# A change to a kernel

A Trainium2 kernel in Tile for eight cores. Each change is traced through the code before it is run; then its result is given, and at the end why.

## The inputs

From the reference program:

~~~python
D_MODEL = 1024
BATCH = 1
SEQ = 2048
DEPTH = 1
DEC_BATCH = 1
DEC_SEQ = 1024
PAST_LEN = 128
CONV_WIDTH = 512
CONV_KERNEL = 31
N_HEADS = 4
HEAD_DIM = 64
V_DIM = 2 * HEAD_DIM
ATTN_WIDTH = N_HEADS * V_DIM
QK_WIDTH = N_HEADS * 2 * HEAD_DIM
ROPE_THETA = 10000.0
Q_BLOCK = 128
ALPHA = (2.0 * DEPTH) ** 0.25
BETA = (8.0 * DEPTH) ** -0.25
LN_EPS = 1e-5
SPLIT_SIZES = (CONV_WIDTH, CONV_WIDTH, CONV_WIDTH,
               QK_WIDTH, QK_WIDTH, ATTN_WIDTH,
               ATTN_WIDTH,
               D_MODEL, D_MODEL)
IN_WIDTH = sum(SPLIT_SIZES)
SPLIT_POINTS = tuple(int(v) for v in np.cumsum(SPLIT_SIZES)[:-1])
kernel_name = "hybrid_conformer_diffattn_encoder"
_first_inputs = setup_float32
_narrow_inputs = setup_float32
~~~

The reference program's inputs, by name, type and shape, before any split over the cores:

~~~text
x_prompt: bfloat16 [1, 2048, 1024]
x_sample: bfloat16 [1, 1024, 1024]
w_in: bfloat16 [1, 1024, 5632]
b_in: bfloat16 [1, 5632]
conv_dw: bfloat16 [1, 31, 512]
conv_dw_b: bfloat16 [1, 512]
conv_ln_g: bfloat16 [1, 512]
conv_ln_b: bfloat16 [1, 512]
w_conv_proj: bfloat16 [1, 512, 1024]
b_conv_proj: bfloat16 [1, 1024]
lam_q1: bfloat16 [1, 64]
lam_k1: bfloat16 [1, 64]
lam_q2: bfloat16 [1, 64]
lam_k2: bfloat16 [1, 64]
subln_g: bfloat16 [1, 128]
w_attn_o: bfloat16 [1, 512, 1024]
w_out: bfloat16 [1, 1024, 1024]
b_out: bfloat16 [1, 1024]
ln_g: bfloat16 [1, 1024]
ln_b: bfloat16 [1, 1024]
~~~

## The kernel

This version passes the check below.

~~~python
import ml_dtypes
import numpy as np
import concourse.bass as bass
from concourse import mybir
from concourse.libnrt import PhysicalAddress, get_dma_mask_from_physical
from concourse.libnrt_rust import logical_to_physical_core_id
BF = mybir.dt.bfloat16
F32 = mybir.dt.float32
I32 = mybir.dt.int32
AF = mybir.ActivationFunctionType
ALU = mybir.AluOpType
X = mybir.AxisListType.X
NC = 8
SEQ, DSEQ, D = 2048, 1024, 1024
SP, SS = SEQ // NC, DSEQ // NC
T = SP + SS
HALO = 15
TH = T + 4 * HALO
TAPS = 31
CW = SP + 2 * HALO + SS + 2 * HALO
CN = CW - 2 * HALO
ALPHA = 2.0 ** 0.25
LAM_INIT = 0.2
EPS = 1e-5
OSC = 2.0 ** -20
OCLAMP = 3.0e19 * OSC
SSQ_MAX = 3.4028234663852886e38 * OSC * OSC
GROUPS = [list(range(8))]
C_GA, C_GB, C_CG, C_Q, C_K, C_V, C_AG, C_MC, C_MA = 0, 512, 1024, 1536, 2048, 2560, 3072, 3584, 4608
B_DWB, B_LNG, B_LNB, B_CP, B_SUB = 44, 48, 52, 56, 64
KS = 4 * SS
V1 = 4 * 129
VP = 2 * V1 + 4
ARMS = 512
NPE = 24
SAFE = 64.0 * 60.0 * 60.0
def input_shard_spec():
    return {}
def _tables():
    bf = ml_dtypes.bfloat16
    inv = 1.0 / np.power(10000.0, np.arange(0, 64, 2, dtype=np.float32) / 64.0)
    inv128 = np.tile(inv, 4)
    tab = np.zeros((NC, 128, 2 * T + 64), dtype=np.float32)
    for r in range(NC):
        pos = np.concatenate([r * SP + np.arange(SP), r * SS + np.arange(SS)]).astype(np.float32)
        ang = inv128[:, None] * pos[None, :]
        tab[r, :, 0:T] = np.cos(ang)
        tab[r, :, T:2 * T] = np.sin(ang)
        tab[r, :, 2 * T:2 * T + 60] = 1.0
        if r == 0:
            tab[r, :, 2 * T:2 * T + 15] = 0.0
            tab[r, :, 2 * T + 30:2 * T + 45] = 0.0
        if r == NC - 1:
            tab[r, :, 2 * T + 15:2 * T + 30] = 0.0
            tab[r, :, 2 * T + 45:2 * T + 60] = 0.0
    cst = np.zeros((128, 4, 128), dtype=np.float32)
    cst[:, 0, :] = np.eye(128)
    for p in range(128):
        c, d = divmod(p, 64)
        if d < 32:
            cst[c * 64 + d + 32, 1, p] = -1.0
        else:
            cst[c * 64 + d - 32, 1, p] = 1.0
    cst[0:64, 2, 0:64] = 1.0
    cst[64:128, 2, 64:128] = 1.0
    cst[:, 3, :] = 1.0 / 512.0
    return tab.astype(bf), cst.astype(bf)
def kernel(tc, ins, outs):
    nc = tc.nc
    tab_np, cst_np = _tables()
    tab_d = nc.inline_tensor(tab_np, name="pos_tables")
    cst_d = nc.inline_tensor(cst_np, name="const_mats")
    pid = nc.sync.partition_id()
    w_in = ins["w_in"][0]
    import contextlib
    with contextlib.ExitStack() as st:
        st.enter_context(tc.manual_schedule())
        def sbp(name, bufs=1):
            return st.enter_context(tc.sbuf_pool(name=name, bufs=bufs))
        cp = sbp("cp")
        wp = sbp("wp", 4)
        ep = sbp("ep", 4)
        tp = sbp("tp", 2)
        sp_ = sbp("small", 4)
        pg = st.enter_context(tc.psum_pool(name="pg", bufs=2))
        pss = st.enter_context(tc.psum_pool(name="pss", bufs=2))
        pso = st.enter_context(tc.psum_pool(name="pso", bufs=2))
        mode = [0, "gosgos"]
        def gt(dt=F32, n=512):
            k = mode[1][mode[0] % len(mode[1])]
            mode[0] += 1
            if k == "o":
                return pso.tile([128, n], dt, name="o")
            if k == "s":
                w = pss.tile([128, 2 * n], dt, name="s")
                return w[:, 0:n]
            return pg.tile([128, n], dt, name="g")
        xp, xs = ins["x_prompt"][0], ins["x_sample"][0]
        cst = cp.tile([128, 4, 128], BF, name="cst")
        nc.scalar.dma_start(out=cst[:], in_=cst_d[:])
        ident, perm, bones, omean = cst[:, 0, :], cst[:, 1, :], cst[:, 2, :], cst[:, 3, :]
        def wload(c0, q=None, parts=1):
            t = wp.tile([128, 8, 512], BF, name="w")
            src = w_in[:, c0:c0 + 512].rearrange("(a p) f -> p a f", p=128)
            n = 512 // parts
            for i in range(parts):
                (q or nc.sync).dma_start(out=t[:, :, i * n:(i + 1) * n], in_=src[:, :, i * n:(i + 1) * n])
            return t
        w_gb = wp.tile([128, 8, 512], BF, name="w")
        gsrc = w_in[:, C_GB:C_GB + 512].rearrange("(a p) f -> p a f", p=128)
        xn = cp.tile([128, 3, D], BF, name="xn")
        xh = ep.tile([128, D], BF, name="e")
        nc.scalar.dma_start(out=w_gb[:, 0:4, :], in_=gsrc[:, 0:4, :])
        nc.sync.dma_start(out=xn[:, 0, :], in_=xp[bass.ds(pid * SP, 128), :])
        nc.sync.dma_start(out=xn[:, 1, :], in_=xp[bass.ds(pid * SP + 128, 128), :])
        nc.sync.dma_start(out=xn[:, 2, :], in_=xs[bass.ds(pid * SS, 128), :])
        apid = nc.scalar.partition_id()
        nc.scalar.dma_start(out=xh[0:15, :], in_=xp[bass.ds((apid * SP + SEQ - HALO) % SEQ, HALO), :])
        nc.scalar.dma_start(out=xh[15:30, :], in_=xp[bass.ds((apid * SP + SP) % SEQ, HALO), :])
        nc.scalar.dma_start(out=xh[30:45, :], in_=xs[bass.ds((apid * SS + DSEQ - HALO) % DSEQ, HALO), :])
        nc.scalar.dma_start(out=xh[45:60, :], in_=xs[bass.ds((apid * SS + SS) % DSEQ, HALO), :])
        nc.sync.dma_start(out=w_gb[:, 4:8, :], in_=gsrc[:, 4:8, :])
        brow = cp.tile([128, 128], BF, name="brow")
        nc.vector.memset(brow[:], 0.0)
        def rowload(r0, ap, n):
            nc.gpsimd.dma_start(out=brow[r0:r0 + n, :], in_=ap.rearrange("(n p) -> n p", p=128))
        rowload(0, ins["b_in"][0], 44)
        rowload(B_DWB, ins["conv_dw_b"][0], 4)
        rowload(B_LNG, ins["conv_ln_g"][0], 4)
        rowload(B_LNB, ins["conv_ln_b"][0], 4)
        rowload(B_CP, ins["b_conv_proj"][0], 8)
        rowload(B_SUB, ins["subln_g"][0], 1)
        cdw = cp.tile([TAPS, 512], BF, name="cdw")
        nc.gpsimd.dma_start(out=cdw[:], in_=ins["conv_dw"][0])
        w_ga = wload(C_GA)
        tab = cp.tile([128, 2 * T + 64], BF, name="tab")
        nc.sync.dma_start(out=tab[:], in_=tab_d[bass.ds(pid, 1), :, :].rearrange("o p f -> p (o f)"))
        cosT, sinT, msk = tab[:, 0:T], tab[:, T:2 * T], tab[:, 2 * T:2 * T + 60]
        w_k = wload(C_K)
        w_v = wload(C_V)
        bcst = cp.tile([128, 512 + 3 * D], BF, name="bcst")
        nc.sync.dma_start(out=bcst[:, 0:512], in_=ins["b_in"][0, C_V:C_V + 512].partition_broadcast(128))
        lamv = cp.tile([128, 4, 64], BF, name="lamv")
        for i, n in enumerate(("lam_q1", "lam_k1", "lam_q2", "lam_k2")):
            nc.sync.dma_start(out=lamv[:, i, :], in_=ins[n][0].partition_broadcast(128))
        xT = cp.tile([128, 8, TH], BF, name="xT")
        for i in range(4):
            n = 128 if i < 3 else 60
            ps = gt(BF, 1024)
            for k in range(8):
                src = xn[:, i, k * 128:(k + 1) * 128] if i < 3 else xh[0:60, k * 128:(k + 1) * 128]
                nc.tensor.transpose(ps[:, k * 128:k * 128 + n], src, ident if i < 3 else cst[0:60, 0, 0:60])
            o, s = xT[:, :, i * 128:i * 128 + n], ps[:].rearrange("p (k t) -> p k t", k=8)[:, :, 0:n]
            nc.vector.tensor_copy(o[:, 0:4], s[:, 0:4])
            nc.scalar.copy(o[:, 4:8], s[:, 4:8])
        bT = cp.tile([128, 128], F32, name="bT")
        ps = gt(BF, 1024)
        nc.tensor.transpose(ps[:, 0:128], brow[:], ident)
        nc.vector.tensor_copy(bT[:], ps[:, 0:128])
        bTh = cp.tile([128, 128], F32, name="bTh")
        nc.vector.tensor_scalar(bTh[:], in0=bT[:], scalar1=0.5, scalar2=None, op0=ALU.mult)
        cw = cp.tile([128, 4, 32], F32, name="cw")
        ps = gt(BF, 1024)
        for a in range(4):
            nc.tensor.transpose(ps[:, a * 32:a * 32 + TAPS], cdw[:, a * 128:(a + 1) * 128], cst[0:TAPS, 0, 0:TAPS])
        nc.vector.tensor_copy(cw[:, :, 0:TAPS], ps[:, 0:128].rearrange("p (a t) -> p a t", a=4)[:, :, 0:TAPS])
        agsc = cp.tile([128, 1], F32, name="agsc")
        nc.vector.tensor_scalar(agsc[:], in0=bT[:, B_SUB:B_SUB + 1], scalar1=0.5 * (1.0 - LAM_INIT), scalar2=None, op0=ALU.mult)
        agb = cp.tile([128, 4], F32, name="agb")
        nc.vector.tensor_scalar(agb[:], in0=bT[:, C_AG // 128:C_AG // 128 + 4], scalar1=agsc[:], scalar2=None, op0=ALU.mult)
        cgb = cp.tile([128, 4], F32, name="cgb")
        nc.vector.tensor_scalar(cgb[:], in0=bT[:, C_CG // 128:C_CG // 128 + 4], scalar1=0.25, scalar2=None, op0=ALU.mult)
        mhalf = cp.tile([128, 1], F32, name="mhalf")
        nc.gpsimd.memset(mhalf[:], -0.5)
        def lam_setup():
            lp = sp_.tile([128, 2, 64], F32, name="lp", bufs=1)
            nc.vector.tensor_tensor(lp[:, 0, :], lamv[:, 0, :], lamv[:, 1, :], op=ALU.mult)
            nc.vector.tensor_tensor(lp[:, 1, :], lamv[:, 2, :], lamv[:, 3, :], op=ALU.mult)
            ls = sp_.tile([128, 2], F32, name="ls")
            nc.vector.tensor_reduce(ls[:], in_=lp[:], axis=X, op=ALU.add)
            le = sp_.tile([128, 2], F32, name="le")
            nc.scalar.activation(out=le[:], in_=ls[:], func=AF.Exp)
            nlam = cp.tile([128, 2], F32, name="nlam")
            nc.vector.memset(nlam[:, 0:1], OSC)
            nc.vector.tensor_scalar(nlam[:, 1:2], in0=le[:, 1:2], scalar1=le[:, 0:1], scalar2=-LAM_INIT, op0=ALU.subtract, op1=ALU.add)
            nc.vector.tensor_scalar(nlam[:, 1:2], in0=nlam[:, 1:2], scalar1=OSC, scalar2=None, op0=ALU.mult)
            return nlam
        def proj(wt, j, n):
            ps = gt()
            for k in range(8):
                nc.tensor.matmul(ps[:, 0:n], lhsT=wt[:, k, j * 128:(j + 1) * 128], rhs=xT[:, k, 0:n], start=k == 0, stop=k == 7)
            return ps
        def bcol(c0, j):
            return c0 // 128 + j
        u = cp.tile([128, 4, CW], BF, name="u")
        uh = cp.tile([128, 4, 60], BF, name="uh")
        def glu(a):
            ps = proj(w_gb, a, TH)
            tb = tp.tile([128, 512], F32, name="tb")
            i = bcol(C_GB, a)
            nc.scalar.activation(out=tb[:, 0:TH], in_=ps[:, 0:TH], func=AF.Tanh, scale=0.5, bias=bTh[:, i:i + 1])
            ps = proj(w_ga, a, TH)
            av = tp.tile([128, 512], F32, name="av")
            i = bcol(C_GA, a)
            nc.scalar.activation(out=av[:, 0:TH], in_=ps[:, 0:TH], func=AF.Identity, scale=0.5, bias=bTh[:, i:i + 1])
            nc.vector.scalar_tensor_tensor(u[:, a, 15:15 + SP], in0=tb[:, 0:SP], scalar=1.0, in1=av[:, 0:SP], op0=ALU.add, op1=ALU.mult)
            nc.vector.scalar_tensor_tensor(u[:, a, 301:301 + SS], in0=tb[:, SP:T], scalar=1.0, in1=av[:, SP:T], op0=ALU.add, op1=ALU.mult)
            nc.vector.scalar_tensor_tensor(uh[:, a, :], in0=tb[:, T:TH], scalar=1.0, in1=av[:, T:TH], op0=ALU.add, op1=ALU.mult)
            for j, o in enumerate((0, 15 + SP, 30 + SP, 45 + SP + SS)):
                nc.gpsimd.tensor_tensor(u[:, a, o:o + 15], uh[:, a, j * 15:j * 15 + 15], msk[:, j * 15:j * 15 + 15], op=ALU.mult)
        accs = [tp.tile([128, CN], F32, name=f"acc{a}", bufs=1) for a in range(4)]
        def taps(eng, a, n=TAPS):
            acc = accs[a]
            for j in range(n):
                if j == 0:
                    eng.tensor_scalar(acc[:], in0=u[:, a, 0:CN], scalar1=cw[:, a, 0:1], scalar2=bT[:, B_DWB + a:B_DWB + a + 1], op0=ALU.mult, op1=ALU.add)
                else:
                    eng.scalar_tensor_tensor(acc[:], in0=u[:, a, j:j + CN], scalar=cw[:, a, j:j + 1], in1=acc[:], op0=ALU.mult, op1=ALU.add)
                yield
        vq = []
        def run(q, n):
            while n and q:
                g = q.pop(0)
                try:
                    next(g)
                    q.append(g)
                    n -= 1
                except StopIteration:
                    pass
        def vec(n):
            run(vq, n)
        payk = cp.tile([128, 4 * SP], BF, name="payk")
        payv = cp.tile([128, VP], BF, name="payv")
        pays = cp.tile([128, KS + V1], BF, name="pays")
        qT = cp.tile([128, 4, T], BF, name="qT")
        qst = cp.tile([128, 4], F32, name="qst")
        kP = cp.tile([128, NC, 4 * SP], BF, name="kP")
        vP = cp.tile([128, NC, VP], BF, name="vP")
        kvS = cp.tile([128, NC, KS + V1], BF, name="kvS")
        pv3 = payv[:, 0:2 * V1].rearrange("p (t h e) -> p t h e", t=2, h=4)
        ps3 = pays[:, KS:KS + V1].rearrange("p (h e) -> p h e", h=4)
        nc.gpsimd.memset(pv3[:, :, :, 128:129], 1.0)
        nc.gpsimd.memset(ps3[:, :, 128:129], 1.0)
        def rope(wt, c0, h, dst, stat, eng):
            ps = proj(wt, h, T)
            kb = tp.tile([128, CN], BF, name="kb")
            i = bcol(c0, h)
            nc.scalar.activation(out=kb[:, 0:T], in_=ps[:, 0:T], func=AF.Identity, bias=bT[:, i:i + 1])
            t1 = tp.tile([128, CN], BF, name="t1")
            eng.tensor_tensor(t1[:, 0:T], kb[:, 0:T], cosT, op=ALU.mult)
            yield
            ps2 = gt()
            nc.tensor.matmul(ps2[:, 0:T], lhsT=perm, rhs=kb[:, 0:T], start=True, stop=True)
            t2 = tp.tile([128, CN], BF, name="t2")
            nc.vector.tensor_tensor(t2[:, 0:T], ps2[:, 0:T], sinT, op=ALU.mult)
            for o, c, n in dst:
                nc.vector.tensor_tensor(o, t1[:, c:c + n], t2[:, c:c + n], op=ALU.add)
            yield
            sq = tp.tile([128, CN], BF, name="sq")
            for o, c, n in dst:
                nc.scalar.activation(out=sq[:, c:c + n], in_=o, func=AF.Square)
            yield
            ps4 = gt()
            nc.tensor.matmul(ps4[:, 0:T], lhsT=bones, rhs=sq[:, 0:T], start=True, stop=True)
            nc.vector.tensor_reduce(stat, in_=ps4[:, 0:T], axis=X, op=ALU.max)
            yield
        def vproj(t):
            ps = gt()
            for k in range(8):
                nc.tensor.matmul(ps[:], lhsT=xT[:, k, t * 128:(t + 1) * 128], rhs=w_v[:, k, :], start=k == 0, stop=k == 7)
            dst = pv3[:, t, :, 0:128] if t < 2 else ps3[:, :, 0:128]
            nc.vector.tensor_tensor(dst, ps[:].rearrange("p (h e) -> p h e", h=4), bcst[:, 0:512].rearrange("p (h e) -> p h e", h=4), op=ALU.add)
        kst = cp.tile([128, 4], F32, name="kst")
        b_out, ln_g, ln_b = (bcst[:, 512 + i * D:512 + (i + 1) * D] for i in range(3))
        nc.gpsimd.dma_start(out=b_out, in_=ins["b_out"][0].partition_broadcast(128))
        for a in range(4):
            glu(a)
            if a == 0:
                nc.vector.tensor_scalar(b_out, in0=b_out, scalar1=1.0 / ALPHA, scalar2=None, op0=ALU.mult)
                for t in range(3):
                    nc.gpsimd.tensor_tensor(xn[:, t, :], xn[:, t, :], b_out, op=ALU.add)
            else:
                vq.append(taps(nc.vector, a, TAPS - NPE if a == 1 else TAPS))
                vec(4 if a < 3 else 2)
        w_q = wload(C_Q)
        w_cg = wload(C_CG)
        kr = []
        for h in range(4):
            kr.append(rope(w_k, C_K, h, [(payk[:, h * SP:(h + 1) * SP], 0, SP), (pays[:, h * SS:(h + 1) * SS], SP, SS)], kst[:, h:h + 1], nc.gpsimd))
            next(kr[h])
            if h >= 1:
                next(kr[h - 1])
            vec(1)
        w_ag = wload(C_AG)
        with tc.collective(replica_groups=GROUPS, shared_outs=[kP[:], vP[:], kvS[:]], sems=3) as cc:
            incs = []
            def bcast(n, o, i):
                incs.append(cc.remote_dma_broadcast_einops(o[:], i[:], remote_sem=cc.sems[n], repeat="R p f -> S p R f"))
            vproj(0)
            next(kr[3])
            vec(2)
            next(kr[0])
            next(kr[1])
            bcast(0, kP, payk)
            vproj(1)
            vec(2)
            next(kr[0])
            next(kr[1])
            next(kr[2])
            next(kr[3])
            vproj(2)
            next(kr[2])
            next(kr[3])
            nc.vector.tensor_scalar(payv[:, 2 * V1:VP], in0=kst[:], scalar1=1.02, scalar2=None, op0=ALU.mult)
            vec(2)
            bcast(1, vP, payv)
            bcast(2, kvS, pays)
            for n, o in enumerate((kP, vP, kvS)):
                cc.wait_inc(cc.sems[n], incs[n], acquire=[o[:]])
        for i, n in ((1, "ln_g"), (2, "ln_b")):
            nc.gpsimd.dma_start(out=bcst[:, 512 + i * D:512 + (i + 1) * D], in_=ins[n][0].partition_broadcast(128))
        dgs = {}
        def conv_diag(a, j0):
            n = TAPS - j0
            cwb = sp_.tile([128, TAPS, 1], BF, name="cwb", bufs=2)
            nc.vector.tensor_copy(cwb[:, j0:TAPS, 0], cw[:, a, j0:TAPS])
            dg = wp.tile([128, 4096], BF, name="w") if a == 0 else cp.tile([128, n * 128], BF, name="dg1")
            dgs[a] = dg[:, 0:n * 128].rearrange("p (j q) -> p j q", j=n)
            nc.gpsimd.tensor_tensor(dgs[a], ident.unsqueeze(1).to_broadcast([128, n, 128]), cwb[:, j0:TAPS, :].to_broadcast([128, n, 128]), op=ALU.mult)
        def conv_pe(a, j0):
            ps = gt()
            for j in range(j0, TAPS):
                nc.tensor.matmul(ps[:, 0:CN], lhsT=dgs[a][:, j - j0, :], rhs=u[:, a, j:j + CN], start=j == j0, stop=j == TAPS - 1)
            if j0 == 0:
                nc.scalar.activation(out=accs[a][:], in_=ps[:, 0:CN], func=AF.Identity, bias=bT[:, B_DWB + a:B_DWB + a + 1])
            else:
                nc.vector.tensor_tensor(accs[a][:], ps[:, 0:CN], accs[a][:], op=ALU.add)
        qr = []
        for h in range(4):
            qr.append(rope(w_q, C_Q, h, [(qT[:, h, :], 0, T)], qst[:, h:h + 1], nc.gpsimd))
            next(qr[h])
            if h >= 1:
                next(qr[h - 1])
            vec(1)
        nlam = lam_setup()
        cg = cp.tile([128, 4, T], BF, name="cg")
        ag = cp.tile([128, 4, T], BF, name="ag")
        def gate(wt, c0, j, dst, hscale, hbias):
            ps = proj(wt, j, T)
            t = tp.tile([128, 512], F32, name="tb")
            i = bcol(c0, j)
            nc.scalar.activation(out=t[:, 0:T], in_=ps[:, 0:T], func=AF.Tanh, scale=0.5, bias=bTh[:, i:i + 1])
            hh = tp.tile([128, 512], F32, name="av")
            nc.scalar.activation(out=hh[:, 0:T], in_=ps[:, 0:T], func=AF.Identity, scale=hscale, bias=hbias)
            nc.vector.scalar_tensor_tensor(dst, in0=t[:, 0:T], scalar=1.0, in1=hh[:, 0:T], op0=ALU.add, op1=ALU.mult)
        sig = cp.tile([128, 16, T], BF, name="sig")
        oc = cp.tile([128, 3, 2, 128], F32, name="oc")
        ss = cp.tile([128, 3, 4], F32, name="ss")
        slow = cp.tile([128, 3, 4, 128], BF, name="slow")
        nc.gpsimd.memset(slow[:], 0.0)
        flagf = cp.tile([128, 1], F32, name="flagf")
        flk = []
        flagt = cp.tile([1, 1], I32, name="flagt")
        oT = cp.tile([128, 4, T], BF, name="oT")
        ones = cp.tile([1, 128], BF, name="ones")
        nc.gpsimd.memset(ones[:], 1.0)
        kP4 = kP[:].rearrange("p r (h t) -> p r h t", h=4)
        kS4 = kvS[:, :, 0:KS].rearrange("p r (h t) -> p r h t", h=4)
        vP5 = vP[:, :, 0:2 * V1].rearrange("p r (t h e) -> p r t h e", t=2, h=4)
        vS5 = kvS[:, :, KS:KS + V1].rearrange("p r (t h e) -> p r t h e", t=1, h=4)
        kmb = sp_.tile([128, 1], BF, name="kmb")
        def flag1():
            km = sp_.tile([128, 4], F32, name="km")
            nc.vector.tensor_reduce(km[:], in_=vP[:, :, 2 * V1:VP].rearrange("p r h -> p h r"), axis=X, op=ALU.max)
            nc.vector.tensor_tensor(km[:], km[:], qst[:], op=ALU.mult)
            km1 = sp_.tile([128, 1], F32, name="km1")
            nc.vector.tensor_reduce(km1[:], in_=km[:], axis=X, op=ALU.max)
            nc.vector.tensor_scalar(kmb[:], in0=km1[:], scalar1=1.02, scalar2=None, op0=ALU.mult)
        def flag2():
            psf = gt(BF, 1024)
            nc.tensor.transpose(psf[0:1, 0:128], kmb[:], ident)
            kmx = sp_.tile([1, 1], BF, name="kmx")
            nc.vector.tensor_reduce(kmx[:], in_=psf[0:1, 0:128], axis=X, op=ALU.max)
            nc.vector.tensor_scalar(flagt[:], in0=kmx[:], scalar1=SAFE, scalar2=None, op0=ALU.is_lt)
            flk.append(kmx)
        def flag3():
            psb = gt()
            nc.tensor.matmul(psb[:, 0:1], lhsT=ones[:], rhs=flk[0][:], start=True, stop=True)
            nc.vector.tensor_scalar(flagf[:], in0=psb[:, 0:1], scalar1=SAFE, scalar2=None, op0=ALU.is_lt)
        def geom(prompt):
            nq = SP if prompt else SS
            k4, v5 = (kP4, vP5) if prompt else (kS4, vS5)
            return nq, 0 if prompt else SP, k4, v5, nq // 128, 512 // nq
        def normalize(oe, t, h):
            o2 = oe[:, 0:258].rearrange("p (c e) -> p c e", c=2)
            r = sp_.tile([128, 2], F32, name="r")
            nc.vector.reciprocal(r[:].rearrange("p (c o) -> p c o", o=1), o2[:, :, 128:129])
            nc.vector.tensor_tensor(r[:], r[:], nlam[:], op=ALU.mult)
            tmp = sp_.tile([128, 128], F32, name="otmp", bufs=2)
            nc.vector.tensor_scalar(tmp[:], in0=o2[:, 1, 0:128], scalar1=r[:, 1:2], scalar2=None, op0=ALU.mult)
            nc.vector.scalar_tensor_tensor(oc[:, t, h % 2, :], in0=o2[:, 0, 0:128], scalar=r[:, 0:1], in1=tmp[:], op0=ALU.mult, op1=ALU.add)
            nc.vector.tensor_scalar(oc[:, t, h % 2, :], in0=oc[:, t, h % 2, :], scalar1=OCLAMP, scalar2=-OCLAMP, op0=ALU.min, op1=ALU.max)
        def fin_sq(t0, t1, h):
            for t in range(t0, t1):
                sq = sp_.tile([128, 128], F32, name="osq", bufs=2)
                nc.scalar.activation(out=sq[:], in_=oc[:, t, h % 2, :], func=AF.Square, accum_out=ss[:, t, h:h + 1])
        fins = {}
        def fin_stat(t0, t1, h):
            n = t1 - t0
            fin = sp_.tile([128, 2], F32, name="fin")
            rr = sp_.tile([128, 2], F32, name="rr")
            nc.vector.tensor_scalar(fin[:, 0:n], in0=ss[:, t0:t1, h], scalar1=SSQ_MAX, scalar2=None, op0=ALU.is_le)
            nc.vector.tensor_scalar(rr[:, 0:n], in0=ss[:, t0:t1, h], scalar1=1.0 / 128.0, scalar2=EPS * OSC * OSC, op0=ALU.mult, op1=ALU.add)
            nc.gpsimd.tensor_tensor(rr[:, 0:n], rr[:, 0:n], mhalf[:].to_broadcast([128, n]), op=ALU.pow)
            fins[0] = (fin, rr)
        def fin_on(t0, t1, h, fast=True):
            fin, rr = fins[0]
            n = t1 - t0
            if fast:
                nc.vector.scalar_tensor_tensor(rr[:, 0:n], in0=rr[:, 0:n], scalar=flagf[:], in1=fin[:, 0:n], op0=ALU.mult, op1=ALU.mult)
                on = tp.tile([128, 2, 128], BF, name="on")
            else:
                nc.vector.tensor_tensor(rr[:, 0:n], rr[:, 0:n], fin[:, 0:n], op=ALU.mult)
                on = slow[:, t0:t1, h, :]
            for t in range(t0, t1):
                (nc.vector if fast else nc.gpsimd).tensor_scalar(on[:, t - t0, :], in0=oc[:, t, h % 2, :], scalar1=rr[:, t - t0:t - t0 + 1], scalar2=None, op0=ALU.mult)
            fins[1] = on
        def fin_tr(t0, t1, h):
            on = fins[1]
            ps = gt()
            for t in range(t0, t1):
                o = ps[:, (t - t0) * 128:(t - t0 + 1) * 128]
                nc.tensor.matmul(o, lhsT=on[:, t - t0, :], rhs=ident, start=True, stop=False)
                nc.tensor.matmul(o, lhsT=slow[:, t, h, :], rhs=ident, start=False, stop=True)
            c = slice(t0 * 128, t1 * 128)
            nc.vector.tensor_tensor(oT[:, h, c], ps[:, 0:(t1 - t0) * 128], ag[:, h, c], op=ALU.mult)
        def fallback():
            flag = nc.values_load(flagt[0:1, 0:1], min_val=0, max_val=1)
            with tc.If(flag == 0):
                for prompt in (False, True):
                    nq, q0, k4, v5, nqt, per = geom(prompt)
                    nr = 4 // nqt
                    ng = NC // nr
                    t0 = 0 if prompt else 2
                    for h in range(4):
                        for qt in range(nqt):
                            o = pso.tile([128, 512], F32, name="o")
                            for c in range(2):
                                ch = slice(c * 64, c * 64 + 64)
                                lq = qT[ch, h, q0 + qt * 128:q0 + (qt + 1) * 128]
                                mx = sp_.tile([128, 4], F32, name="mx")
                                def scores(g):
                                    s = pg.tile([128, 512], F32, name="g")
                                    nc.tensor.matmul(s[:].rearrange("p (r t) -> p r t", r=nr), lhsT=lq, rhs=k4[ch, g * nr:(g + 1) * nr, h, :], start=True, stop=True)
                                    return s
                                for g in range(ng):
                                    s = scores(g)
                                    nc.vector.tensor_reduce(mx[:, g:g + 1], in_=s[:], axis=X, op=ALU.max)
                                nm = sp_.tile([128, 1], F32, name="nm")
                                nc.vector.tensor_reduce(nm[:], in_=mx[:, 0:ng], axis=X, op=ALU.max)
                                nc.vector.tensor_scalar(nm[:], in0=nm[:], scalar1=-0.125, scalar2=None, op0=ALU.mult)
                                for g in range(ng):
                                    s = scores(g)
                                    e = ep.tile([128, 2, 512], BF, name="e")
                                    nc.scalar.activation(out=e[:, 0, :], in_=s[:], func=AF.Exp, scale=0.125, bias=nm[:])
                                    pt = pg.tile([128, 1024], BF, name="g")
                                    for b in range(4):
                                        nc.tensor.transpose(pt[:, b * 128:(b + 1) * 128], e[:, 0, b * 128:(b + 1) * 128], ident)
                                    nc.vector.tensor_copy(e[:, 1, :], pt[:, 0:512])
                                    for b in range(4):
                                        r, tt = g * nr + b // nqt, b % nqt
                                        nc.tensor.matmul(o[:, c * 129:(c + 1) * 129], lhsT=e[:, 1, b * 128:(b + 1) * 128], rhs=v5[:, r, tt, h, :], start=c == 0 and g == 0 and b == 0, stop=c == 1 and g == ng - 1 and b == 3, skip_group_check=True)
                            normalize(o, t0 + qt, h)
                        fin_sq(t0, t0 + nqt, h)
                        fin_stat(t0, t0 + nqt, h)
                        fin_on(t0, t0 + nqt, h, fast=False)
        conv_diag(0, 0)
        conv_diag(1, TAPS - NPE)
        wms = [wload(C_MC)]
        for j in range(4):
            gate(w_cg, C_CG, j, cg[:, j, :], 0.25, cgb[:, j:j + 1])
            if j == 0:
                next(qr[3])
                next(qr[0])
            elif j == 1:
                next(qr[1])
            elif j == 2:
                next(qr[0])
                next(qr[2])
            else:
                next(qr[1])
                next(qr[3])
            vec(1)
        wms.append(wload(C_MC + 512))
        for j in range(4):
            gate(w_ag, C_AG, j, ag[:, j, :], agsc[:], agb[:, j:j + 1])
            if j == 0:
                next(qr[2])
            elif j == 1:
                next(qr[3])
                flag1()
            elif j == 2:
                flag2()
            elif j == 3:
                flag3()
            vec(1 if j != 3 else 0)
        wms.append(wload(C_MA))
        conv_pe(0, 0)
        conv_pe(1, TAPS - NPE)
        wms.append(wload(C_MA + 512))
        vec(7)
        qz = cp.tile([128, 4, T], BF, name="qz")
        nc.vector.tensor_scalar(qz[:], in0=qT[:], scalar1=flagf[:], scalar2=None, op0=ALU.mult)
        fallback()
        mode[1] = "g"
        mps = [None]
        def mgate_half(i):
            g = i // 2
            if i % 2 == 0:
                mps[0] = gt()
            ps = mps[0]
            for k in range(4 * (i % 2), 4 * (i % 2) + 4):
                nc.tensor.matmul(ps[:, 0:T], lhsT=wms[g // 4][:, k, (g % 4) * 128:(g % 4 + 1) * 128], rhs=xT[:, k, 0:T], start=k == 0, stop=k == 7)
            if i % 2 == 1:
                t = tp.tile([128, 512], F32, name="tb")
                c = bcol(C_MC, g)
                nc.scalar.activation(out=t[:, 0:T], in_=ps[:, 0:T], func=AF.Tanh, scale=0.5, bias=bTh[:, c:c + 1])
                nc.gpsimd.tensor_scalar(sig[:, g, :], in0=t[:, 0:T], scalar1=0.5, scalar2=0.5, op0=ALU.mult, op1=ALU.add)
        uf = u[:, :, 0:T]
        ln = {}
        ln["cb"] = [None] * 4
        def ln_copy(a):
            cb = tp.tile([128, CN], BF, name="t2" if a % 2 else "sq")
            if a == 3:
                nc.scalar.copy(cb[:], accs[a][:])
            else:
                nc.gpsimd.tensor_copy(cb[:], accs[a][:])
            ln["cb"][a] = cb
        def ln_mean():
            psm = gt()
            for a in range(4):
                nc.tensor.matmul(psm[:, 0:CN], lhsT=omean, rhs=ln["cb"][a][:], start=a == 0, stop=a == 3)
            mean = tp.tile([128, CN], F32, name="mean", bufs=1)
            nc.vector.tensor_copy(mean[:], psm[:, 0:CN])
            ln["mean"] = mean
            ln["sq"] = []
        def ln_sub(a):
            (nc.vector if a else nc.gpsimd).tensor_tensor(accs[a][:], accs[a][:], ln["mean"][:], op=ALU.subtract)
        def ln_sq(a):
            sq = tp.tile([128, CN], BF, name="kb" if a % 2 else "t1")
            if a == 0:
                nc.gpsimd.tensor_tensor(sq[:], accs[a][:], accs[a][:], op=ALU.mult)
            else:
                nc.scalar.activation(out=sq[:], in_=accs[a][:], func=AF.Square)
            ln["sq"].append(sq)
        def ln_var():
            psv = gt()
            for s, o in enumerate((0, 128, SP + 30)):
                for a in range(4):
                    nc.tensor.matmul(psv[:, s:s + 1], lhsT=ln["sq"][a][:, o:o + 128], rhs=omean[:, 0:1], start=a == 0, stop=a == 3)
            rv = sp_.tile([128, 3], F32, name="rv")
            nc.vector.tensor_scalar(rv[:], in0=psv[:, 0:3], scalar1=EPS, scalar2=None, op0=ALU.add)
            nc.gpsimd.tensor_tensor(rv[:], rv[:], mhalf[:].to_broadcast([128, 3]), op=ALU.pow)
            ln["rv"] = rv
        def ln_diag():
            rv = ln["rv"]
            nc.vector.tensor_scalar(rv[:], in0=rv[:], scalar1=512.0, scalar2=None, op0=ALU.mult)
            ln["dr"] = []
            for s in range(3):
                dr = tp.tile([128, 128], BF, name="dr", bufs=3)
                nc.vector.tensor_scalar(dr[:], in0=ident, scalar1=rv[:, s:s + 1], scalar2=None, op0=ALU.mult)
                ln["dr"].append(dr)
        def ln_rstd():
            psr = gt()
            for s in range(3):
                nc.tensor.matmul(psr[:, s * 128:(s + 1) * 128], lhsT=omean, rhs=ln["dr"][s][:], start=True, stop=True)
            rst = tp.tile([128, T], BF, name="rst", bufs=1)
            nc.vector.tensor_copy(rst[:], psr[:, 0:T])
            ln["rst"] = rst
        def ln_hat(a):
            rst = ln["rst"]
            gcol, bc = bT[:, B_LNG + a:B_LNG + a + 1], bT[:, B_LNB + a:B_LNB + a + 1]
            xhat = tp.tile([128, T], BF, name="xhat")
            nc.gpsimd.tensor_tensor(xhat[:, 0:SP], accs[a][:, 0:SP], rst[:, 0:SP], op=ALU.mult)
            nc.gpsimd.tensor_tensor(xhat[:, SP:T], accs[a][:, SP + 30:CN], rst[:, SP:T], op=ALU.mult)
            hl = tp.tile([128, T], BF, name="hl", bufs=4)
            nc.gpsimd.tensor_scalar(hl[:], in0=xhat[:], scalar1=gcol, scalar2=bc, op0=ALU.mult, op1=ALU.add)
            ln["hl", a] = hl
        def ln_tanh(a):
            t = tp.tile([128, 512], F32, name="av")
            nc.scalar.activation(out=t[:, 0:T], in_=ln["hl", a][:], func=AF.Tanh, scale=0.5)
            ln["t", a] = t
        def ln_post(a):
            hl, t = ln["hl", a], ln["t", a]
            nc.vector.scalar_tensor_tensor(hl[:], in0=t[:, 0:T], scalar=1.0, in1=hl[:], op0=ALU.add, op1=ALU.mult)
            nc.vector.tensor_tensor(uf[:, a, :], hl[:], cg[:, a, :], op=ALU.mult)
        mc = sig[:, 0:8, :]
        wl = {}
        def load_cp():
            wl["cp"] = wp.tile([128, 4, D], BF, name="w")
            nc.sync.dma_start(out=wl["cp"][:], in_=ins["w_conv_proj"][0].rearrange("(a p) f -> p a f", p=128))
        def load_ao():
            wl["ao"] = wp.tile([128, 4, D], BF, name="w")
            nc.sync.dma_start(out=wl["ao"][:], in_=ins["w_attn_o"][0].rearrange("(a p) f -> p a f", p=128))
        def load_o(hf):
            wl[hf] = wp.tile([128, 8, 512], BF, name="w")
            nc.sync.dma_start(out=wl[hf][:], in_=ins["w_out"][0][:, hf * 512:(hf + 1) * 512].rearrange("(a p) f -> p a f", p=128))
        def yconv(d):
            ps = gt()
            for k in range(4):
                nc.tensor.matmul(ps[:, 0:T], lhsT=wl["cp"][:, k, d * 128:(d + 1) * 128], rhs=uf[:, k, :], start=k == 0, stop=k == 3)
            nc.vector.scalar_tensor_tensor(mc[:, d, :], in0=ps[:, 0:T], scalar=bT[:, B_CP + d:B_CP + d + 1], in1=sig[:, d, :], op0=ALU.add, op1=ALU.mult)
        mg = cp.tile([128, 8, T], BF, name="mg")
        yps = {}
        def yattn_mm(t, b, k0=0, k1=4):
            if k0 == 0:
                yps[t, b] = gt()
            ps = yps[t, b]
            for i in range(4):
                d = 4 * b + i
                for k in range(k0, k1):
                    nc.tensor.matmul(ps[:, i * 128:(i + 1) * 128], lhsT=wl["ao"][:, k, d * 128:(d + 1) * 128], rhs=oT[:, k, t * 128:(t + 1) * 128], start=k == 0 and i == 0, stop=k == 3 and i == 3, skip_group_check=True)
        def yattn_out(t, b):
            c, r = slice(t * 128, (t + 1) * 128), slice(4 * b, 4 * b + 4)
            ya = tp.tile([128, 4, 128], BF, name="ya")
            nc.vector.tensor_tensor(ya[:], yps[t, b][:].rearrange("p (d q) -> p d q", d=4), sig[:, 8 + 4 * b:12 + 4 * b, c], op=ALU.mult)
            nc.vector.tensor_tensor(mg[:, r, c], ya[:], mc[:, r, c], op=ALU.add)
        def yattn(t, b):
            yattn_mm(t, b)
            yattn_out(t, b)
        epst = cp.tile([128, 1], F32, name="epst")
        nc.gpsimd.memset(epst[:], EPS)
        zt = {}
        def out_mm(t, q):
            hf = q // 2
            if q == 0:
                zt[t] = [[tp.tile([128, 512], F32, name=n) for n in ("tb", "av")], sp_.tile([128, 2, 6], F32, name="bs"), None]
            if q % 2 == 0:
                zt[t][2] = gt()
            for k in range(4 * (q % 2), 4 * (q % 2) + 4):
                nc.tensor.matmul(zt[t][2][:], lhsT=mg[:, k, t * 128:(t + 1) * 128], rhs=wl[hf][:, k, :], start=k == 0, stop=k == 7)
        def out_z(t, hf):
            z, bs, ps = zt[t]
            nc.vector.scalar_tensor_tensor(z[hf][:], in0=xn[:, t, hf * 512:(hf + 1) * 512], scalar=ALPHA, in1=ps[:], op0=ALU.mult, op1=ALU.add)
            nc.vector.bn_stats(out=bs[:, hf, :], in_=z[hf][:])
        def out_stat(t):
            mv = sp_.tile([128, 2], F32, name="mv")
            nc.vector.bn_aggr(out=mv[:], in_=zt[t][1][:])
            rs = sp_.tile([128, 2], F32, name="rs")
            nc.vector.tensor_scalar(rs[:, 1:2], in0=mv[:, 1:2], scalar1=EPS, scalar2=None, op0=ALU.add)
            nc.gpsimd.tensor_tensor(rs[:, 0:1], rs[:, 1:2], mhalf[:], op=ALU.pow)
            zt[t] += [mv, rs]
        halfs = (slice(0, 512), slice(512, 1024))
        def out_ln(t):
            z, bs, ps, mv, rs = zt[t]
            ob = xn[:, t, :]
            nb = sp_.tile([128, 1], F32, name="nb")
            nc.vector.tensor_scalar(nb[:], in0=mv[:, 0:1], scalar1=rs[:, 0:1], scalar2=-1.0, op0=ALU.mult, op1=ALU.mult)
            for hf, s in enumerate(halfs):
                nc.scalar.activation(out=ob[:, s], in_=z[hf][:], func=AF.Identity, scale=rs[:, 0:1], bias=nb[:])
            for s in halfs:
                nc.gpsimd.tensor_tensor(ob[:, s], ob[:, s], ln_g[:, s], op=ALU.mult)
                nc.gpsimd.tensor_tensor(ob[:, s], ob[:, s], ln_b[:, s], op=ALU.add)
        def out_ln_dve(t):
            z, bs, ps, mv, rs = zt[t]
            ob = xn[:, t, :]
            for hf, s in enumerate(halfs):
                nc.vector.scalar_tensor_tensor(z[hf][:], in0=z[hf][:], scalar=mv[:, 0:1], in1=ln_g[:, s], op0=ALU.subtract, op1=ALU.mult)
            for hf, s in enumerate(halfs):
                nc.vector.scalar_tensor_tensor(ob[:, s], in0=z[hf][:], scalar=rs[:, 0:1], in1=ln_b[:, s], op0=ALU.mult, op1=ALU.add)
        g2 = nc.dram_tensor("gather_s", [NC, 128, D], BF)
        g0 = nc.dram_tensor("gather_p0", [NC, 128, D], BF)
        gS, gP0 = g2[:, :, :], g0[:, :, :]
        gP1 = kvS[:, :, 0:D]
        out_p = outs[0][0].rearrange("(r i p) f -> i r p f", r=NC, i=2)
        out_s = outs[1][0].rearrange("(r p) f -> r p f", r=NC)
        pieces = {
            2: [(0, xn[:, 2, :], lambda r: gS[r], gS, out_s)],
            0: [(1, xn[:, 0, :], lambda r: gP0[r], gP0, out_p[0])],
            1: [(2 + i, xn[i * 64:i * 64 + 64, 1, :], (lambda r, i=i: gP1[i * 64:i * 64 + 64, r, :]), gP1[i * 64:i * 64 + 64],
                 out_p[1][:, i * 64:i * 64 + 64, :].rearrange("r p f -> p r f")) for i in range(2)],
        }
        def send(t):
            cc = ccs[0]
            for arm in tc.SwitchCoreId([mybir.EngineType.Pool, mybir.EngineType.SP], n=ARMS):
                rank = arm.logical % NC
                chip = [logical_to_physical_core_id(arm.logical - rank + r, arm.node_id_4) for r in range(NC)]
                to = PhysicalAddress.from_phys(chip[0], node_id=arm.node_id_4)
                masks = [get_dma_mask_from_physical(p, chip[0]) for p in chip]
                for n, ob, dst, buf, o in pieces[t]:
                    cc.remote_dma(dst(rank), ob, remote_sem=cc.sems[n], pid=to.pnc, routing_id=to.rid, dma_engine_mask=masks[rank])
                if rank == 0:
                    for n, ob, dst, buf, o in pieces[t]:
                        cc.wait_inc(cc.sems[n], sum(m.bit_count() for m in masks), acquire=[buf])
                        nc.sync.dma_start(out=o, in_=buf)
        later = {}
        def at(n, f, *a):
            later.setdefault(n, []).append((f, a))
        seq = [(2, h, g) for h in range(4) for g in range(2)] + [(t, h, g) for t in range(2) for h in range(4) for g in range(4)]
        NG = {0: 4, 1: 4, 2: 2}
        M1 = 29
        for i in range(32):
            at(i * M1 // 32, mgate_half, i)
        at(M1 * 10 // 32, load_cp)
        at(M1 * 18 // 32, load_ao)
        at(M1 * 26 // 32, load_o, 0)
        at(M1, load_o, 1)
        fill = [(yconv, d) for d in range(8)]
        for t in (2, 0):
            fill += [(yattn, t, 0), (yattn, t, 1)]
            fill += [(out_mm, t, 0), (out_mm, t, 1), (out_mm, t, 2), (out_mm, t, 3)]
        L0 = 14
        at(L0 - 4, ln_copy, 0)
        at(L0, vec, 200)
        for a in (1, 2, 3):
            at(L0, ln_copy, a)
        at(L0 + 2, ln_mean)
        for a in range(4):
            at(L0 + 2 + a // 2, ln_sub, a)
            at(L0 + 3 + a // 2, ln_sq, a)
        at(L0 + 6, ln_var)
        at(L0 + 7, ln_diag)
        at(L0 + 8, ln_rstd)
        for a in range(4):
            at(L0 + 9 + a, ln_hat, a)
            at(L0 + 10 + a, ln_tanh, a)
            at(L0 + 11 + a, ln_post, a)
        F0 = L0 + 14
        for i, (f, *a) in enumerate(fill):
            n = F0 + i * (40 - F0) // len(fill)
            at(n, f, *a)
            if f is out_mm:
                t, q = a
                if q % 2:
                    at(n, out_z, t, q // 2)
                if q == 3:
                    at(n, out_stat, t)
                    if t == 2:
                        at(n + 1, out_ln, t)
                        at(n + 1, send, t)
        def qk(n):
            t, h, g = seq[n]
            s = pss.tile([128, 2, 4, 128], F32, name="s")
            for i in range(4):
                r, tt = (g * 4 + i, 0) if t == 2 else divmod(g * 4 + i, 2)
                for c in range(2):
                    k4 = kS4 if t == 2 else kP4
                    nc.tensor.matmul(s[:, c, i, :], lhsT=k4[c * 64:c * 64 + 64, r, h, tt * 128:(tt + 1) * 128], rhs=qz[c * 64:c * 64 + 64, h, t * 128:(t + 1) * 128], start=True, stop=True)
            e = ep.tile([128, 2, 4, 128], BF, name="e")
            nc.scalar.activation(out=e[:], in_=s[:], func=AF.Exp, scale=0.125)
            return e
        os = {}
        def pv(n, e):
            t, h, g = seq[n]
            if g == 0:
                os[0] = pso.tile([128, 512], F32, name="o")
            for i in range(4):
                r, tt = (g * 4 + i, 0) if t == 2 else divmod(g * 4 + i, 2)
                v5 = vS5 if t == 2 else vP5
                for c in range(2):
                    nc.tensor.matmul(os[0][:, c * 129:(c + 1) * 129], lhsT=e[:, c, i, :], rhs=v5[:, r, tt, h, :], start=g == 0 and i == 0 and c == 0, stop=g == NG[t] - 1 and i == 3 and c == 1, skip_group_check=True)
            if g == NG[t] - 1:
                normalize(os[0], t, h)
                if n < len(seq) - 1:
                    for f, m in ((fin_sq, 1), (fin_stat, 2), (fin_on, 3), (fin_tr, 4 if t == 1 else 6)):
                        at(n + m, f, t, t + 1, h)
        def events(n):
            for f, a in later.pop(n, []):
                f(*a)
        ccs = []
        for n in range(0, len(seq), 2):
            if n == 12:
                ccs.append(st.enter_context(tc.collective(replica_groups=GROUPS, shared_outs=[gS, gP0, gP1], sems=4)))
            e0 = qk(n)
            e1 = qk(n + 1)
            events(n)
            pv(n, e0)
            vec(2 if n < 8 else 3)
            events(n + 1)
            pv(n + 1, e1)
            vec(2 if n < 8 else 3)
        n = len(seq)
        mode[1] = "sg"
        fin_sq(1, 2, 3)
        fin_stat(1, 2, 3)
        fin_on(1, 2, 3)
        yattn_mm(1, 0, 0, 3)
        yattn_mm(1, 1, 0, 3)
        fin_tr(1, 2, 3)
        assert not later, later
        for b in range(2):
            yattn_mm(1, b, 3, 4)
        for b in range(2):
            yattn_out(1, b)
        out_ln_dve(0)
        send(0)
        for q in range(4):
            out_mm(1, q)
            if q % 2:
                out_z(1, q // 2)
        out_stat(1)
        out_ln_dve(1)
        send(1)
~~~

## The check

Each version is built for the chip and then run in the instruction-level simulator with its race detector on. The run must end, and the outputs must be finite and agree with the reference within bounds. A version can fail by a data race, a semaphore race, a deadlock, NaN or inf, wrong values, a read of memory that it has not written, or a refusal by the build. The simulator fills memory that was never written with NaN and refuses most reads of bytes that still belong to an earlier tile. Tile gives a tile its slot at its first write; tiles of one tag take their slots in the order in which the code first writes them, while other ready work may be reordered; a deadlock over slots is found when the kernel is built.

## Change 1, to the kernel above

~~~diff
--- before.py
+++ after.py
@@ -331,6 +331,8 @@
             ps = gt()
             for j in range(j0, TAPS):
                 nc.tensor.matmul(ps[:, 0:CN], lhsT=dgs[a][:, j - j0, :], rhs=u[:, a, j:j + CN], start=j == j0, stop=j == TAPS - 1)
+            return ps
+        def conv_evac(a, j0, ps):
             if j0 == 0:
                 nc.scalar.activation(out=accs[a][:], in_=ps[:, 0:CN], func=AF.Identity, bias=bT[:, B_DWB + a:B_DWB + a + 1])
             else:
@@ -423,15 +425,17 @@
                 nc.vector.tensor_tensor(rr[:, 0:n], rr[:, 0:n], fin[:, 0:n], op=ALU.mult)
                 on = slow[:, t0:t1, h, :]
             for t in range(t0, t1):
-                (nc.vector if fast else nc.gpsimd).tensor_scalar(on[:, t - t0, :], in0=oc[:, t, h % 2, :], scalar1=rr[:, t - t0:t - t0 + 1], scalar2=None, op0=ALU.mult)
+                if fast:
+                    nc.vector.scalar_tensor_tensor(on[:, t - t0, :], in0=oc[:, t, h % 2, :], scalar=rr[:, t - t0:t - t0 + 1], in1=slow[:, t, h, :], op0=ALU.mult, op1=ALU.add)
+                    continue
+                nc.gpsimd.tensor_scalar(on[:, t - t0, :], in0=oc[:, t, h % 2, :], scalar1=rr[:, t - t0:t - t0 + 1], scalar2=None, op0=ALU.mult)
             fins[1] = on
         def fin_tr(t0, t1, h):
             on = fins[1]
             ps = gt()
             for t in range(t0, t1):
                 o = ps[:, (t - t0) * 128:(t - t0 + 1) * 128]
-                nc.tensor.matmul(o, lhsT=on[:, t - t0, :], rhs=ident, start=True, stop=False)
-                nc.tensor.matmul(o, lhsT=slow[:, t, h, :], rhs=ident, start=False, stop=True)
+                nc.tensor.matmul(o, lhsT=on[:, t - t0, :], rhs=ident, start=True, stop=True)
             c = slice(t0 * 128, t1 * 128)
             nc.vector.tensor_tensor(oT[:, h, c], ps[:, 0:(t1 - t0) * 128], ag[:, h, c], op=ALU.mult)
         def fallback():
@@ -505,13 +509,17 @@
                 flag3()
             vec(1 if j != 3 else 0)
         wms.append(wload(C_MA))
-        conv_pe(0, 0)
-        conv_pe(1, TAPS - NPE)
-        wms.append(wload(C_MA + 512))
-        vec(7)
         qz = cp.tile([128, 4, T], BF, name="qz")
         nc.vector.tensor_scalar(qz[:], in0=qT[:], scalar1=flagf[:], scalar2=None, op0=ALU.mult)
+        mode[1] = "s"
+        ps0 = conv_pe(0, 0)
+        mode[1] = "gosgos"
+        wms.append(wload(C_MA + 512))
         fallback()
+        conv_evac(0, 0, ps0)
+        vec(5)
+        conv_evac(1, TAPS - NPE, conv_pe(1, TAPS - NPE))
+        vec(3)
         mode[1] = "g"
         mps = [None]
         def mgate_half(i):
@@ -639,10 +647,16 @@
                 zt[t][2] = gt()
             for k in range(4 * (q % 2), 4 * (q % 2) + 4):
                 nc.tensor.matmul(zt[t][2][:], lhsT=mg[:, k, t * 128:(t + 1) * 128], rhs=wl[hf][:, k, :], start=k == 0, stop=k == 7)
+        def out_z2(t, hf):
+            z, bs, ps = zt[t]
+            def fz():
+                nc.vector.scalar_tensor_tensor(z[hf][:], in0=xn[:, t, hf * 512:(hf + 1) * 512], scalar=ALPHA, in1=ps[:], op0=ALU.mult, op1=ALU.add)
+            def fb():
+                nc.vector.bn_stats(out=bs[:, hf, :], in_=z[hf][:])
+            return fz, fb
         def out_z(t, hf):
-            z, bs, ps = zt[t]
-            nc.vector.scalar_tensor_tensor(z[hf][:], in0=xn[:, t, hf * 512:(hf + 1) * 512], scalar=ALPHA, in1=ps[:], op0=ALU.mult, op1=ALU.add)
-            nc.vector.bn_stats(out=bs[:, hf, :], in_=z[hf][:])
+            for f in out_z2(t, hf):
+                f()
         def out_stat(t):
             mv = sp_.tile([128, 2], F32, name="mv")
             nc.vector.bn_aggr(out=mv[:], in_=zt[t][1][:])
@@ -651,16 +665,22 @@
             nc.gpsimd.tensor_tensor(rs[:, 0:1], rs[:, 1:2], mhalf[:], op=ALU.pow)
             zt[t] += [mv, rs]
         halfs = (slice(0, 512), slice(512, 1024))
-        def out_ln(t):
+        def out_norm(t):
             z, bs, ps, mv, rs = zt[t]
             ob = xn[:, t, :]
             nb = sp_.tile([128, 1], F32, name="nb")
             nc.vector.tensor_scalar(nb[:], in0=mv[:, 0:1], scalar1=rs[:, 0:1], scalar2=-1.0, op0=ALU.mult, op1=ALU.mult)
             for hf, s in enumerate(halfs):
                 nc.scalar.activation(out=ob[:, s], in_=z[hf][:], func=AF.Identity, scale=rs[:, 0:1], bias=nb[:])
+        def out_gb(t, eng):
+            ob = xn[:, t, :]
             for s in halfs:
-                nc.gpsimd.tensor_tensor(ob[:, s], ob[:, s], ln_g[:, s], op=ALU.mult)
-                nc.gpsimd.tensor_tensor(ob[:, s], ob[:, s], ln_b[:, s], op=ALU.add)
+                eng.tensor_tensor(ob[:, s], ob[:, s], ln_g[:, s], op=ALU.mult)
+            for s in halfs:
+                eng.tensor_tensor(ob[:, s], ob[:, s], ln_b[:, s], op=ALU.add)
+        def out_ln(t):
+            out_norm(t)
+            out_gb(t, nc.gpsimd)
         def out_ln_dve(t):
             z, bs, ps, mv, rs = zt[t]
             ob = xn[:, t, :]
@@ -725,9 +745,11 @@
             at(L0 + 9 + a, ln_hat, a)
             at(L0 + 10 + a, ln_tanh, a)
             at(L0 + 11 + a, ln_post, a)
-        F0 = L0 + 14
+        F0 = L0 + 15
         for i, (f, *a) in enumerate(fill):
             n = F0 + i * (40 - F0) // len(fill)
+            if i >= len(fill) - 2:
+                break
             at(n, f, *a)
             if f is out_mm:
                 t, q = a
@@ -783,16 +805,23 @@
         mode[1] = "sg"
         fin_sq(1, 2, 3)
         fin_stat(1, 2, 3)
+        out_mm(0, 2)
+        out_mm(0, 3)
+        z0, b0 = out_z2(0, 1)
+        z0()
         fin_on(1, 2, 3)
+        b0()
+        out_stat(0)
         yattn_mm(1, 0, 0, 3)
         yattn_mm(1, 1, 0, 3)
         fin_tr(1, 2, 3)
         assert not later, later
+        out_norm(0)
         for b in range(2):
             yattn_mm(1, b, 3, 4)
         for b in range(2):
             yattn_out(1, b)
-        out_ln_dve(0)
+        out_gb(0, nc.vector)
         send(0)
         for q in range(4):
             out_mm(1, q)
~~~

### Trace

1. The hunks in order.
- `conv_pe` now only fills a PSUM tile and returns it. `conv_evac` holds the copy or add into `accs[a]`.
- `fin_on`, fast path: DVE `scalar_tensor_tensor` computes `oc*rr + slow` into `on`. `fin_tr` loses the matmul that added `slow`, and the first one gets `stop=True`.
- Before the attention loop, `qz` is made first. `conv_pe(0, 0)` draws from tag `s`, and the last `wload` and `fallback()` follow. Both evacuations and `conv_pe(1, 7)` come after the fallback, and `vec(7)` becomes `vec(5)` plus `vec(3)`.
- `out_z2` splits z and bn_stats into two closures. `out_ln` splits into `out_norm` and `out_gb`.
- `F0` goes from 28 to 29, and the last two fill entries leave the event list.
- In the tail, `out_mm(0, 2)`, `out_mm(0, 3)`, z, stats and norm of tile 0 are written by hand. `out_gb(0, nc.vector)` replaces `out_ln_dve(0)`.

2. PSUM slots. `pg` has 2 slots of one bank. `pss` has 2 slots of `[128, 1024]` F32, 4 KiB or two banks each. `pso` has 2 of one bank. The sum is 2+4+2 = 8 banks, unchanged. With `mode[1] = "s"`, the index is `mode[0] % 1 = 0`, so ps0 is `w[:, 0:512]` of an `s` tile, and columns 0:CN (CN = 414) stay in its first bank. Could ps0, live across `fallback()`, starve the fallback? The fallback writes only `pso.tile(... name="o")` and `pg.tile(... name="g")`, so `s` is not asked for there. Earlier `s` tiles from gates and flags all have their readers written before.

3. The `w` tag has 4 slots. At `wms.append(wload(C_MA + 512))` the live ones are dg of conv 0, `wms[0]`, `wms[1]` and `wms[2]`, so the fourth weight tile needs dg's slot. dg's last readers are the 31 matmuls of `conv_pe(0, 0)`, and these still precede the load. `conv_pe(1, 7)` runs after it, but its dg is `cp.tile(... name="dg1")`, outside this tag. Had both matmul groups moved past the load there would be a cycle; only the harmless one moved.

4. `accs`. For a = 0 no `taps` generator exists (`vq.append` is in the `else` for a = 1..3), so `conv_evac(0, 0, ps0)` is the first writer, and its first reader is `ln_copy(0)` at event 10. For a = 1, `taps(nc.vector, 1, 7)` overwrites at j = 0, far earlier, in the glu loop; later taps and the PSUM add only accumulate, so their relative order does not alter the sum. Is any tap missed? `at(L0, vec, 200)` at event 14 drains `vq` before `ln_copy` 1..3.

5. Does anything overwrite `u` before the moved `conv_pe(1, 7)`? `uf` is written by `ln_post` from event 25 on, whereas this matmul group is written before the loop. Its read range is j+CN up to 30+414 = 444 = CW, unchanged.

6. `qz` needs `qT` and `flagf`. `flag3()` wrote `flagf` in the `ag` gate loop at j = 3. All `qr` stages were consumed there or before, so moving `qz` ahead of the conv is safe.

7. `fin_on`. Operands: in0 `oc` F32 [128,128], a [128,1] F32 scalar, in1 `slow` BF [128,128], out BF. All are in SBUF from partition 0, so the different-quadrant hazard cannot arise. `slow` is initialised by `nc.gpsimd.memset(slow[:], 0.0)` and rewritten only in the fallback. Flag 1: `slow` is zero and `on` equals the old value. Flag 0: `rr` is multiplied by `flagf` = 0, `oc` is clamped to ±OCLAMP, so 0 + slow gives `slow` exactly in bf16. The old PE sum gave the same. The single matmul with `start=True, stop=True` clears the bits and overwrites its columns; the group has t1-t0 = 1, so there is only one column block. In the slow path the Pool line is kept and `continue` skips nothing else.

8. Fill events. len(fill) = 8 + 2·6 = 20 and n = 29 + 11i//20. First: i = 0 gives 29, after `ln_post(3)` at 28. Middle: `out_mm(2, 0..3)`, i = 10..13, fall at 34, 35, 35, 36; `out_ln(2)` and `send` at 37. Last kept: i = 16, 17, `out_mm(0, 0)` at 37 and `out_mm(0, 1)` with `out_z(0, 0)` at 38. The break drops i = 18, 19, together with `out_z(0, 1)` and `out_stat(0)`, which the tail supplies. The largest `fin_tr` event is 35+4 = 39, so `assert not later` holds.

9. Can two open `g` tiles block a third? `out_mm(2, 0)` holds one from 34 to 35 with no other taker between. `out_mm(2, 2)` at 35 holds one while `fin_tr` at 35 takes the other, and at 36 `out_mm(2, 3)` and `out_z` free it before `yattn(0, 0)` takes its tile. `out_mm(0, 0)` is closed at 38 before `fin_tr` at 39. Inputs exist: `oT` for t = 0 ends with `fin_tr` at 29, and `wl[1]` is loaded at 29.

10. Tail slots in mode "sg". The six draws are out_mm(0,2), yattn(1,0), yattn(1,1), fin_tr, out_mm(1,0), out_mm(1,2), alternating from either parity. Each kind gets three draws over 2 slots. The first draw of its kind repeating is freed in time: out_mm(0,2) is read by `z0()` before yattn is written, and yattn tiles are read by `yattn_out` before out_mm(1,0). The partial groups of `yattn_mm(1, b, 0, 3)` sit in their own banks, so fin_tr's `start` cannot clear their bits.

11. Tail data. `out_z2(0, 1)` unpacks `zt[0]` after `out_mm(0, 2)` stored the new tile, while the list still has 3 entries. `b0()` follows `z0()`, and bn_stats for half 0 came at event 38, so `bn_aggr` sees both. `out_stat(0)` extends the list to five, and `out_norm(0)` unpacks five. `z0` reads `xn[:, 0, :]` before `out_norm` overwrites it. `tb`/`av` have 2 slots: `zt[1]` needs those of `zt[2]`, last read by `out_ln(2)` at 37.

12. `out_gb(0, nc.vector)` multiplies and adds bf16 in place with `ln_g`, `ln_b`, then `send(0)` reads. It rounds three times in bf16, as the sample tile does in `out_ln(2)`; values near unit scale move by some 2^-8 relative, so the unseen bound is a small risk. `out_ln_dve` still serves tile 1.

13. Weighing. No slot cycle, unwritten read or lost dependency was found. The riskiest new access is ps0 held over the conditional block; the fallback's use of only `o` and `g` closes it. Next is the added rounding in tile 0. The forecast is that the version passes.

Verdict before the run: it passes the check (chance of passing: 90 in 100).

### Result

The version passed the check.

## Why change 1 passed

A near version deadlocked:

~~~text
concourse.bass_interp.DeadlockException: Deadlock detected!
Tile g_855 (needed by I-852, BassTileConditionalBlock from kernel.py::443) is waiting for a slot of tag 'g' (without tag= or offset=, a tile's tag is its name) of pool 'pg' (bufs=2); only 1 of that tag's slots is held (by g_804), but this control-flow block can't start until as many are free as its body uses.
If the tiles on a line above must be live at the same time, raise bufs= for their tag or give some of them another tag.
Core 0, ins I-2489, InstActivation from kernel.py::337 deadlocked waiting for instruction I-852, BassTileConditionalBlock from kernel.py::443 to start in instruction I-2489
[cut]
~~~

From that version to this one:

~~~diff
--- before.py
+++ after.py
@@ -512,5 +512,7 @@
         qz = cp.tile([128, 4, T], BF, name="qz")
         nc.vector.tensor_scalar(qz[:], in0=qT[:], scalar1=flagf[:], scalar2=None, op0=ALU.mult)
+        mode[1] = "s"
         ps0 = conv_pe(0, 0)
+        mode[1] = "gosgos"
         wms.append(wload(C_MA + 512))
         fallback()
~~~

The easiest place to break was the conv 0 sum: `ps0 = conv_pe(0, 0)` is filled before `fallback()` and read only by `conv_evac(0, 0, ps0)` after it, so its PSUM slot stays held across the `tc.If`. The rule comes from the message: a control-flow block "can't start until as many are free as its body uses". The body writes `pg.tile(... name="g")` for the scores and again for `pt`, and `pso.tile(... name="o")`, but no `s`.

The line that holds is `mode[1] = "s"`: `gt()` then takes `ps0` from `pss`, which the block never asks for. `mode[1] = "gosgos"` afterwards restores the rotation.

The near version lacks just these two lines. Its `ps0` was the 52nd draw of `gt()`, index 51 % 6 = 3 of "gosgos", so a `g` tile: the `g_804` of the message. One of the two `pg` slots stayed held, so block I-852 could not start. The activation I-2489, at line 337 the one in `conv_evac`, came after the block. The activation waited for the block, and the block for the slot that the activation would free. The build found this, so no program reached a chip.

In the passing kernel before the change, both evacuations stood before `fallback()`, so no such tile was open there.

The trace in hindsight. Step 2 decided it: it named `ps0` as live across `fallback()` and closed the doubt by the tags the body writes, `o` and `g`. It did not state the message's stricter rule that the whole block needs its slots free first, but the closure meets it. Recounted: CN = 414, 20 fill entries, events 34, 35, 35, 36 for `out_mm(2, 0..3)`, last `fin_tr` at 39, six tail draws. Step 3's aside that moving both groups past the load "would be a cycle" is a guess, not run: a move past the load alone adds no shown wait on it. The pass settles the doubt of step 12 about the unseen bound for three bf16 roundings in tile 0, and step 9's slot question for the build.

To carry over. When a change keeps a PSUM tile open across a `tc.If` and reads it afterwards, check which tag the tile really draws, rotation included, and whether the block's body needs every slot of that tag.
